# A change to a kernel

A Trainium2 kernel in raw Bass. Each change is traced through the code before it is run; then its result is given, and at the end why.

## The inputs

From the reference program:

~~~python
D_MODEL = 1024
BATCH = 1
SEQ = 1024
DEPTH = 1
DEC_BATCH = 1
DEC_SEQ = 32
PAST_LEN = 1024
CHUNK = 64
D_MIX = D_MODEL
D_RET = D_MIX // 2
H_RET = 4
DK_RET = D_RET // H_RET
DV_RET = DK_RET
D_CONV = D_MIX - D_RET
CONV_W = 3
D_IN = 4 * D_RET + 3 * D_CONV
ROPE_THETA = 10000.0
RMS_EPS = 1e-6
PEER_HEADS = 8
N_KEYS = 128
N_EXPERTS = N_KEYS * N_KEYS
PEER_TOPK = 16
D_KEY = 256
D_KEY_HALF = D_KEY // 2
PEER_BLOCK = 256
kernel_name = "hybrid_retention_shortconv_peer_stream_step"
_drawn_inputs = setup_inputs
def setup_inputs(seed: int = 0) -> dict:
    key = jax.random.key(seed)
    ks = jax.random.split(key, 16)
    nrm = jax.random.normal
    f32 = jnp.float32
    return {
        "x_prompt": nrm(ks[0], (BATCH, SEQ, D_MODEL), f32),
        "x_sample": nrm(ks[1], (DEC_BATCH, DEC_SEQ, D_MODEL), f32),
        "state_ret": nrm(ks[2], (DEPTH, DEC_BATCH, H_RET, DK_RET, DV_RET), f32),
        "state_conv": nrm(ks[3], (DEPTH, DEC_BATCH, CONV_W - 1, D_CONV), f32),
        "norm_mix_g": 1.0 + 0.02 * nrm(ks[4], (DEPTH, D_MODEL), f32),
        "w_in": nrm(ks[5], (DEPTH, D_MODEL, D_IN), f32) * D_MODEL ** -0.5,
        "conv_w": nrm(ks[6], (DEPTH, CONV_W, D_CONV), f32) * CONV_W ** -0.5,
        "w_out": nrm(ks[7], (DEPTH, D_MIX, D_MODEL), f32) * D_MIX ** -0.5,
        "norm_ffn_g": 1.0 + 0.02 * nrm(ks[8], (DEPTH, D_MODEL), f32),
        "peer_wq": nrm(ks[9], (DEPTH, D_MODEL, PEER_HEADS * D_KEY), f32) * D_MODEL ** -0.5,
        "peer_keys1": nrm(ks[10], (DEPTH, PEER_HEADS, N_KEYS, D_KEY_HALF), f32) * D_KEY_HALF ** -0.5,
        "peer_keys2": nrm(ks[11], (DEPTH, PEER_HEADS, N_KEYS, D_KEY_HALF), f32) * D_KEY_HALF ** -0.5,
        "peer_u": nrm(ks[12], (DEPTH, N_EXPERTS, D_MODEL), f32) * D_MODEL ** -0.5,
        "peer_v": nrm(ks[13], (DEPTH, N_EXPERTS, D_MODEL), f32) * PEER_HEADS ** -0.5,
        "norm_final_g": 1.0 + 0.02 * nrm(ks[14], (D_MODEL,), f32),
    }
def setup_inputs(seed=0):
    import zlib
    import numpy as np
    out = dict(_drawn_inputs(seed))
    spreads = {}
    factors = {'norm_ffn_g': 2.89, 'norm_final_g': 2.874}
    for name, (base, spread) in spreads.items():
        noise = np.random.default_rng([zlib.crc32(name.encode()), seed]).standard_normal(out[name].shape)
        drawn = base * np.exp(spread * noise) if base else spread * noise
        out[name] = __import__('jax').numpy.asarray(drawn.astype(out[name].dtype))
    for name, factor in factors.items():
        out[name] = (out[name] * factor).astype(out[name].dtype)
    return out
~~~

## The kernel

This version passes the check below. Parts that the changes do not touch are left out, as marked.

~~~python
from contextlib import ExitStack
import concourse.bass as bass
from concourse import mybir
F32 = mybir.dt.float32
I32 = mybir.dt.int32
U32 = mybir.dt.uint32
ALU = mybir.AluOpType
ACT = mybir.ActivationFunctionType
AX_X = mybir.AxisListType.X
P = 128
D = 1024
KC = D // P
SEQ = 1024
DEC = 32
TOK = SEQ + DEC
TILES = SEQ // P
SAMPLE = TILES
H = 4
RET = H * P
CH = (D - RET) // P
PH = 8
BLK = 2 * PH
NK = 128
TOPK = 16
STEPS = PH * TOPK
QUADS = P // DEC
TOTAL = TILES * STEPS + STEPS // QUADS
RING = 7
BUFFERS = 3
UNIT = 256
# ... lines 31 to 33 left out
LOWEST = -3.0e38
GROUPS = [(0, 1), (2, 3), (4, 5), (6, 7, SAMPLE)]
ORDERS = [(0, 1), (2, 3), (4, 5), (SAMPLE, 6, 7)]
RANK = {t: r for r, t in enumerate(t for order in ORDERS for t in order)}
FIRST = -2 * STEPS
# ... lines 39 to 43 left out
def rows_of(t):
    return P if t < SAMPLE else DEC
def group_of(t):
    return min(t // 2, len(GROUPS) - 1)
def base_of(j):
    return 2 * STEPS * (j - 1)
def width(j):
    return sum(rows_of(t) for t in GROUPS[j])
def column(t):
    return P * (t - GROUPS[group_of(t)][0])
def place(t):
    return ORDERS[group_of(t)].index(t)
def first_use_at(j):
    return base_of(j) + USE_AT[j]
def conv_at(j):
    return first_use_at(j) + USE_EVERY * RET_UNITS * (1 if j == 0 else len(GROUPS[j]))
# ... lines 60 to 78 stand in the diff
    return SCORES.index((h, t))
def pick(h, t):
    return CHOICES.index((h, t))
# ... lines 82 to 87 left out
def keys_at(h, t):
    n = pass_of(h, t)
    return copy_at(n) + 1 + (3 if t == SAMPLE else 7 * PASSES[n][2].index(t))
# ... lines 91 to 96 stand in the diff
def copies_before(slot):
    return sum(1 + (width(p[0]) > 2 * P) for p in PASSES if p[3] < slot)
def copied(n):
    return copies_before(PASSES[n][3] + 1)
def scores_before(slot):
    return sum(keys_at(h, t) < slot for h, t in SCORES)
def turns_before(slot):
    return sum(x[0] < slot for x in TURNS)
def uses_of(j):
    out = []
# ... lines 107 to 113 stand in the diff
    for v in range(CONV_UNITS):
        out.append(("ChB"[v % 3], v, None, conv_at(j) + USE_EVERY * v))
    return sorted(out, key=lambda x: x[3])
USES = [uses_of(j) for j in range(len(GROUPS))]
# ... lines 118 to 123 stand in the diff
    return "act" if by_act else "dve", sum((k in ("ret", "C")) == by_act for k in flat)
def taken_all(j):
    flat = [x[0] for u in USES[:j + 1] for x in u]
    by_act = sum(k in ("ret", "C") for k in flat)
    return by_act, len(flat) - by_act
# ... lines 129 to 148 left out
def layer_kernel(nc, xT, x, w_ret, w_conv, w_out, wq, keysT, uv, g_mix, g_ffn, g_fin, conv_par,
                 ret_state, cos_sin, decay_p, decay_s, edge_p, edge_s, block_decay, ident, sel, iota,
                 y, out_ret_p, out_ret_s, out_conv_p, out_conv_s):
    with ExitStack() as ctx:
        def sb(name, shape, dt=F32):
            return ctx.enter_context(nc.sbuf_tensor(name, shape, dt))
        def sem(name):
            return ctx.enter_context(nc.semaphore(name))
        wide = max(width(j) for j in range(len(GROUPS)))
        ring = sb("ring", [P, RING, 2 * D])
        w_out_sb = sb("w_out_sb", [P, KC, D])
        keys_sb = sb("keys_sb", [P, BLK, NK])
        stream = sb("stream", [P, BUFFERS, 2 * D])
        xn_in = sb("xn_in", [P, KC * wide])
        qkvg = sb("qkvg", [P, 2, 4 * RET])
        conv_out = sb("conv_out", [P, CH, wide])
        conv_tmp = sb("conv_tmp", [P, 2, wide + 4])
# ... lines 166 to 180 left out
        x1 = sb("x1", [P, 2, D])
        xn = sb("xn", [P, 3, D])
        dots = sb("dots", [P, RING])
        weights = sb("weights", [P, RING])
        g_ffn_sb = sb("g_ffn_sb", [P, D])
        g_fin_sb = sb("g_fin_sb", [P, D])
        ident_sb = sb("ident_sb", [P, P])
        iota_sb = sb("iota_sb", [P, TOPK])
        decay_p_sb = sb("decay_p_sb", [P, H, P])
        decay_s_sb = sb("decay_s_sb", [DEC, H, DEC])
        edge_p_sb = sb("edge_p_sb", [P, 2, H])
        edge_s_sb = sb("edge_s_sb", [DEC, 2, H])
# ... lines 193 to 204 stand in the diff
        ret_o = rot[:, 0:H, :]
# ... lines 206 to 212 stand in the diff
        sum_T = [xn[:, t % 3, :].rearrange("p (k t) -> p k t", k=KC) for t in range(TILES + 1)]
        folded_T = xn[:, 0, 0:KC * DEC].rearrange("p (k t) -> p k t", k=KC)
        def xn_of_group(j):
            return xn_in[:, 0:KC * width(j)].rearrange("p (k c) -> p k c", k=KC)
        def xnT_of_group(j):
            return turn[:, 0:KC * width(j)].rearrange("p (k c) -> p k c", k=KC)
        def qk_of(t):
            return qkvg[:, t % 2, 0:2 * RET] if t < SAMPLE else x1[:, 0, :]
        def vg_of(t):
            return qkvg[:, t % 2, 2 * RET:] if t < SAMPLE else xn[:, 0, :]
# ... lines 223 to 228 left out
        def x1_of(t):
            return x1[:, t % 2, :] if t < SAMPLE else xn_in[:, 0:D]
        def xn_of(t):
            return xn[:, t % 3, :] if t < SAMPLE else xn_in[:, D:2 * D]
        def scores_of(t, h):
# ... lines 234 to 239 stand in the diff
        x1_ps = ctx.enter_context(nc.psum_tensor("x1_ps", [P, D], F32))
# ... lines 241 to 247 stand in the diff
            w = pass_width(n)
            return mm[:, PASSES[n][5], s * 2 * P:s * 2 * P + w] if w <= 2 * P else mm[:, s, 0:w]
# ... lines 250 to 256 left out
        def xnT_of_pass(n):
            j, h, tiles = PASSES[n][:3]
            if tiles == (0,):
                return xnT_of_first()
            at = column(tiles[0])
# ... lines 262 to 277 stand in the diff
                                                     sem("qkT_copied"))
        scores_ready, decayed_ready, ret_ready = sem("scores_ready"), sem("decayed_ready"), sem("ret_ready")
        ret_squared, ret_rooted, gated = sem("ret_squared"), sem("ret_rooted"), sem("gated")
        gatedT_ready, gatedT_copied = sem("gatedT_ready"), sem("gatedT_copied")
        wout_done, x1_ready, x1_squared, xn_ready = (sem("wout_done"), sem("x1_ready"), sem("x1_squared"),
                                                     sem("xn_ready"))
        xnT_ready, xnT_copied = sem("xnT_ready"), sem("xnT_copied")
        queried, query_copied, keyed, keyed_copied = (sem("queried"), sem("query_copied"), sem("keyed"),
# ... lines 286 to 288 left out
        quads_idx, quads_gate, quads_xn = sem("quads_idx"), sem("quads_gate"), sem("quads_xn")
        dve_op = sem("dve_op")
        landed = [sem(f"landed{i}") for i in range(RING)]
        slot_free = sem("slot_free")
        dotted, gelu_done, weighed, scaled = sem("dotted"), sem("gelu_done"), sem("weighed"), sem("scaled")
        sum_started, sum_copied, folded, sum_back = (sem("sum_started"), sem("sum_copied"), sem("folded"),
                                                     sem("sum_back"))
# ... lines 296 to 304 stand in the diff
                eng.wait_ge(s, value)
        def advance(programs, slot):
# ... lines 307 to 309 left out
        def started(*generators):
            return [[g, FIRST - 1] for g in generators]
        def bc(ap, axis, n):
            ap = ap.unsqueeze(axis)
# ... lines 314 to 319 stand in the diff
            return g // STEPS, g % STEPS
        def end_of(t):
# ... lines 322 to 324 left out
        def y_before_out(j):
            return max(2 * j - 1, 0)
# ... lines 327 to 343 stand in the diff
                    return pass_end(j) - 1, queried, 2 * (j + 1)
                if kind == "ret" and j == 0:
# ... lines 346 to 349 left out
            def load_stream():
                for i, (_, _, kind, j, n) in enumerate(STREAM):
                    if i < BUFFERS:
                        yield FIRST
                    else:
                        slot, semaphore, count = used(i - BUFFERS)
                        yield slot + 1
                        sp.wait_ge(semaphore, count)
                    dst = stream[:, i % BUFFERS, :]
                    if kind == "ret":
                        sp.dma_start(dst, w_ret[n if j else RING]).then_inc(stream_in[i % BUFFERS], 16)
                    elif kind == "conv":
                        sp.dma_start(dst.rearrange("p (u n) -> p u n", u=2),
                                     w_conv[2 * n:2 * n + 2].rearrange("u p n -> p u n")).then_inc(stream_in[i % BUFFERS], 16)
                    else:
                        sp.dma_start(dst.rearrange("p (b k n) -> p b k n", b=2, k=KC),
# ... lines 366 to 383 stand in the diff
                    yield mix_at(SAMPLE) + 20
                    sp.wait_ge(gated, RANK[SAMPLE] + 1)
                    sp.wait_ge(sum_started, t - 1)
                else:
                    yield base_of(j) + (STEPS + 2 if t % 2 else 12)
# ... lines 389 to 397 stand in the diff
                yield end_of(t) + 8
                sp.wait_ge(y_ready, t + 1)
                sp.dma_start(y[t * P:t * P + n, :], xn[0:n, t % 3, :]).then_inc(y_out[t % 3], 16)
            def store_states():
                j = len(GROUPS) - 1
                yield out_at(SAMPLE)
                sp.wait_ge(tails_ready, 2 * CH)
                sp.dma_start(out_conv_p, new_tail[:, :, 0, :]).then_inc(tails_out, 16)
                sp.dma_start(out_conv_s, new_tail[:, :, 1, :]).then_inc(tails_out, 16)
                yield mix_at(7) + 20
# ... lines 408 to 414 stand in the diff
                advance(programs, slot)
            sp.wait_ge(state_out, 32)
            sp.wait_ge(tails_out, 32)
# ... lines 418 to 420 left out
        def _(pool):
            for g in range(TOTAL):
# ... lines 423 to 428 left out
                if g >= RING:
                    pool.wait_ge(slot_free, g - RING + 1)
                else:
                    pool.wait_ge(projected, use_at(0, "ret", g, 1) + 1)
                rows = idx[:, 1 if t == SAMPLE else t % 4, k:k + 1]
                pool.indirect_dma_start(ring[:, g % RING, :], None, uv,
# ... lines 435 to 460 stand in the diff
                        if unit:
                            act.wait_ge(dve_took, taken(j, q - 1)[1])
                        act.activation(gate_c[:, 0:width(j)], bank[:, 0:width(j)], ACT.Copy).then_inc(act_took, 1)
                        continue
                    n, at = rows_of(t), (unit % 4) * UNIT
                    if unit in (0, 4):
                        wait(act, x1_ready, GROUPS[j][0])
                        if t == SAMPLE:
                            act.wait_ge(sum_started, 5)
                            y_stored(act, 3)
                    dst = qk_of(t) if unit < 4 else vg_of(t)
                    act.activation(dst[0:n, at:at + UNIT], bank[0:n, 0:UNIT], ACT.Copy).then_inc(act_took, 1)
# ... lines 473 to 493 left out
            def out(t):
# ... lines 495 to 497 left out
                act.wait_ge(x1_ready, r + 1)
                if 3 <= t < SAMPLE:
                    y_stored(act, t - 3)
                act.activation(xn_of(t)[0:n, :], x1_of(t)[0:n, :], ACT.Square,
                               accum_out=stat[0:n, 4:5]).then_inc(x1_squared, 1)
                act.wait_ge(x1_squared, 2 * r + 1)
# ... lines 504 to 512 stand in the diff
                for i in range(2):
                    yield slot + 2 + i
                    act.wait_ge(xnT_ready, 2 * c + i + 1)
                    act.activation(dst[:, i * 4:(i + 1) * 4, :],
                                   tp[:, i, :].rearrange("p (h c) -> p h c", h=4)[:, :, 0:n],
                                   ACT.Copy).then_inc(xnT_copied, 1)
# ... lines 519 to 554 left out
            def finish(t):
# ... lines 556 to 562 left out
                act.activation(xn[0:n, t % 3, :], x1_ps[0:n, :], ACT.Square,
                               accum_out=stat[0:n, 6:7]).then_inc(sum_squared, 1)
                act.wait_ge(sum_squared, 2 * t + 1)
# ... lines 566 to 572 stand in the diff
            for slot in range(FIRST, 0):
                advance(programs, slot)
# ... lines 575 to 595 left out
        def _(pe):
            def item_in(kind, j, n, t=None):
                if kind == "ret" and j == 0 and n < RING:
                    pe.wait_ge(ret_in[n], 16)
                    return ring[:, n, :]
                if kind == "ret" and j == 0:
                    n = t
# ... lines 603 to 641 stand in the diff
                        if unit % 2 == 0:
                            item = item_in("conv", j, unit // 2).rearrange("p (u k n) -> p u k n", u=2, k=KC)
                        for k in range(KC):
                            yield slot + k // 3
                            ins = pe.matmul(bank[:, 0:w], item[:, unit % 2, k, :], xnj[:, k, :],
                                            start=(k == 0), stop=(k == KC - 1))
                    ins.then_inc(projected, 1)
# ... lines 649 to 684 left out
            def out(t):
                n, r, j = rows_of(t), RANK[t], group_of(t)
                at = out_at(t)
                for k in range(KC):
                    yield at + k
                    if k == 0:
# ... lines 691 to 693 left out
                        pe.wait_ge(dve_took, taken_all(j)[1])
                        wait(pe, x1_ready, r)
                        wait(pe, y_ready, y_before_out(j))
                    lhsT = gatedT_of(t)[:, k, 0:n] if k < H else conv_out[:, k - H, column(t):column(t) + n]
                    for i in range(2):
                        ins = pe.matmul(x1_ps[0:n, i * 512:(i + 1) * 512], lhsT,
# ... lines 700 to 715 stand in the diff
                for m, (j, h, tiles, slot, pace, _) in enumerate(PASSES):
                    yield slot
                    pe.wait_ge(xnT_copied, 2 * turns_before(slot))
                    if m == 0:
# ... lines 720 to 725 stand in the diff
                        pe.wait_ge(dve_took, by_dve)
                    weight = item_in("wq", m, h).rearrange("p (b k n) -> p b k n", b=2, k=KC)
                    for s in range(2):
                        for k in range(KC):
                            yield slot + (KC * s + k) // pace
                            ins = pe.matmul(query_bank(m, s), weight[:, s, k, :], xnT_of_pass(m)[:, k, :],
# ... lines 732 to 748 left out
            def back(t):
# ... lines 750 to 752 left out
                pe.wait_ge(x1_ready, x1_before_back(t))
                wait(pe, y_ready, t)
# ... lines 755 to 757 left out
                    total_T = folded_T
                for c in range(KC):
# ... lines 760 to 766 stand in the diff
                advance(programs, slot)
            for g in range(TOTAL):
                advance(programs, g)
                t, k = tile_of(g)
                if k == 0:
# ... lines 772 to 778 stand in the diff
                    for c in range(KC):
                        ins = pe.matmul(expert_sum[:, c * P:c * P + n], x1_of(t)[0:n, c * P:(c + 1) * P],
                                        ident_sb[0:n, 0:n], is_transpose=True, start=(c % 4 == 0), stop=False,
                                        skip_group_check=True)
                    ins.then_inc(sum_started, 1)
                pe.wait_ge(scaled, g + 1)
                for c in range(KC):
                    ins = pe.matmul(expert_sum[:, c * P:(c + 1) * P], ring[:, g % RING, D + c * P:D + (c + 1) * P],
# ... lines 787 to 792 left out
        def _(dve):
            done = [0]
            def op(ins):
                ins.then_inc(dve_op, 1)
# ... lines 797 to 819 stand in the diff
                length = prompt + (2 + DEC) * sample
                pieces = [(0, prompt, 0), (prompt, w, 2)] if sample else [(0, w, 0)]
                for c in range(CH):
                    qh, qb = use_at(j, "h", 3 * c + 1), use_at(j, "B", 3 * c + 2)
                    yield USES[j][qh][3] + 4
                    if j == 0 and c == 0:
                        dve.wait_ge(par_in, 16)
# ... lines 827 to 864 left out
            def retention(t):
# ... lines 866 to 871 left out
                qk = qk_of(t)[0:n].rearrange("p (g c) -> p g c", g=2 * H)
                half = P // 2
# ... lines 874 to 889 stand in the diff
                dve.wait_ge(rotated, r + 1)
                op(dve.tensor_tensor(k_dec[0:n], rot[0:n, H:, :], bc(edge[0:n, 1, :], 2, P), ALU.mult))
# ... lines 892 to 894 left out
                dve.tensor_tensor(decayed[0:n, :, 0:n], mm[0:n, 0, :].rearrange("p (h c) -> p h c", h=H)[:, :, 0:n],
                                  decay[:, :, :], ALU.mult).then_inc(decayed_ready, 1)
# ... lines 897 to 921 left out
            def out(t):
# ... lines 923 to 926 left out
                dve.wait_ge(x_in[2 if t == SAMPLE else t % 2], 16 if t == SAMPLE else 16 * (t // 2 + 1))
                x1t = x1_of(t)[0:n, :]
# ... lines 929 to 934 stand in the diff
                                         ALU.mult, ALU.mult).then_inc(xn_ready, 1)
            def best16(values, indices, s, rest, read=None):
# ... lines 937 to 939 left out
                ins = dve.match_replace(rest, values[:, 0:8], s, LOWEST)
# ... lines 941 to 1007 left out
            def finish(t):
# ... lines 1009 to 1014 left out
                    dve.tensor_reduce(folded_T[:, :, :], sums, AX_X, ALU.add).then_inc(folded, 1)
                yield end_of(t) + 5
# ... lines 1017 to 1026 stand in the diff
                advance(programs, slot)
            for g in range(TOTAL):
                t, k = tile_of(g)
# ... lines 1030 to 1045 left out
    half = P // 2
# ... lines 1047 to 1049 left out
    cos_sin = np.stack([np.concatenate([cos, cos], 1), np.concatenate([-sin, sin], 1)], 1)
    lg = np.log1p(-np.exp2(-5.0 - np.arange(H))).astype(f).astype(np.float64)
    scale = P ** -0.5
# ... lines 1053 to 1060 left out
    ds, es, cs = tables(DEC, DEC)
    eye = np.eye(P, dtype=f)
    sel = np.tile(np.eye(DEC, dtype=f), (QUADS, 1))
    iota = np.tile(np.arange(TOPK, dtype=f), (P, 1))
    return dict(cos_sin=cos_sin, decay_p=dp, decay_s=ds, edge_p=ep, edge_s=es, ident=eye, sel=sel, iota=iota), (cp, cs)
# ... lines 1066 to 1074 left out
    w_ret = by_chunk[:, :, 0:4 * RET].reshape(KC, P, -1, UNIT).transpose(2, 1, 0, 3).reshape(-1, P, KC * UNIT)
# ... lines 1076 to 1082 left out
        xT=x.T, x=x, w_ret=w_ret, w_conv=w_conv,
        w_out=a(w_out)[0].reshape(KC, P, D).transpose(1, 0, 2),
        wq=a(peer_wq)[0].reshape(KC, P, BLK, P).transpose(2, 1, 0, 3),
        keysT=keys.transpose(2, 0, 1),
        uv=np.concatenate([a(peer_u)[0], a(peer_v)[0]], 1),
        g_mix=a(norm_mix_g)[0].reshape(KC, P).T,
        g_ffn=np.broadcast_to(a(norm_ffn_g), (P, D)),
        g_fin=np.broadcast_to(a(norm_final_g)[None], (P, D)),
        conv_par=np.concatenate([by_channel(a(conv_w)[0]), by_channel(a(state_conv)[0, 0])], 2),
# ... lines 1092 to 1107 left out
    def conv(v):
        return v.transpose(2, 1, 0).reshape(1, 1, 2, CH * P)
    return (y[None, :SEQ], y[None, SEQ:], ret(r["out_ret_p"]), conv(r["out_conv_p"]),
            ret(r["out_ret_s"]), conv(r["out_conv_s"]))
~~~

## The check

Each version is built for the chip and then run in the instruction-level simulator with its race detector on. The run must end, and the outputs must be finite and agree with the reference within bounds. A version can fail by a data race, a semaphore race, a deadlock, NaN or inf, wrong values, a read of memory that it has not written, or a refusal by the build. The simulator fills memory that was never written with NaN and refuses most reads of bytes that still belong to an earlier tile.

## Change 1, to the kernel above

~~~diff
--- before.py
+++ after.py
@@ -60,19 +60,31 @@
 def mix_at(t):
     j = group_of(t)
     if t == 1:
-        return 1
+        return 4
     return conv_at(j) + (24 if j in (1, 2) else 4) + MIX_EVERY * place(t)
 def out_at(t):
     j = group_of(t)
     return max(mix_at(t) + 22, conv_at(j) + USE_EVERY * CONV_UNITS + 2 + 10 * place(t))
-TURNS = [(out_at(0) + 14, 0, False), (mix_at(1) + 23, 0, True), (out_at(1) + 13, 1, True)]
+def x_turn_at(t):
+    if t < 2:
+        return first_use_at(0) - 4 + 16 * t
+    return first_use_at(group_of(t)) - 10 + 4 * place(t)
+def residual_stays(t):
+    return t < 2 or t in (2, 4)
+TURNS = [(x_turn_at(t), t, "x") for t in RANK]
+TURNS += [(out_at(0) + 14, 0, "first"), (mix_at(1) + 23, 0, "xn"), (out_at(1) + 13, 1, "xn")]
 for j in range(1, len(GROUPS)):
-    TURNS += [(out_at(ORDERS[j][-1]) + 12 + 3 * place(t), t, True) for t in ORDERS[j]]
-PASSES = [(0, 0, (0,), -130, 4, 0), (0, 1, (0,), -124, 4, 0), (0, 2, (0,), 6, 2, 1), (0, 3, (0,), 22, 2, 1)]
-PASSES += [(0, h, (0, 1), 40 + 14 * (h - 4), 2, 0) for h in range(4, PH)]
+    TURNS += [(out_at(ORDERS[j][-1]) + 12 + 3 * place(t), t, "xn") for t in ORDERS[j]]
+TURNS.sort()
+def x_turn(t):
+    return [x[1:] for x in TURNS].index((t, "x"))
+def last_turn_at(j):
+    return max(x[0] for x in TURNS if group_of(x[1]) == j and x[2] == "xn")
+PASSES = [(0, 0, (0,), -130, 4, 0), (0, 1, (0,), -106, 4, 0), (0, 2, (0,), 12, 3, 1), (0, 3, (0,), 22, 2, 1)]
+PASSES += [(0, h, (0, 1), 43 + 14 * (h - 4), 3, 0) for h in range(4, PH)]
 PASSES += [(0, h, (1,), 96 + 7 * h, 3, 0) for h in range(4)]
 for j in range(1, len(GROUPS)):
-    PASSES += [(j, h, GROUPS[j], TURNS[RANK[ORDERS[j][-1]] + 1][0] + 5 + 15 * h, 2, 0) for h in range(PH)]
+    PASSES += [(j, h, GROUPS[j], last_turn_at(j) + 5 + 15 * h, 2, 0) for h in range(PH)]
 SCORES = [(h, t) for _, h, tiles, *_ in PASSES for t in tiles]
 CHOICES = [c for c in SCORES if c[1] != SAMPLE] + [c for c in SCORES if c[1] == SAMPLE]
 def score(h, t):
@@ -91,6 +103,8 @@
 def scores_at(h, t):
     return keys_at(h, t) + (1 if PASSES[pass_of(h, t)][4] > 2 else 2)
 def choose_at(h, t):
+    if (h, t) == (1, 0):
+        return 0
     return choose_at(PH - 1, t - 1) + 7 * (h + 1) if t == SAMPLE else scores_at(h, t) + 1
 def passes_before(slot):
     return sum(p[3] < slot for p in PASSES)
@@ -107,7 +121,7 @@
     for u in range(RET_UNITS):
         if j == 0:
             out.append(("ret", u, 0, first_use_at(0) + USE_EVERY * u))
-            out.append(("ret", u, 1, -118 + 4 * (u - 1) if u else out_at(0) + 9))
+            out.append(("ret", u, 1, [out_at(0) + 9, -118, -114, -110, 0, 1, 2, 3][u]))
             continue
         for i, t in enumerate(GROUPS[j]):
             out.append(("ret", u, t, first_use_at(j) + USE_EVERY * (u * len(GROUPS[j]) + i)))
@@ -118,6 +132,13 @@
 USES_BEFORE = [sum(len(u) for u in USES[:j]) for j in range(len(GROUPS) + 1)]
 def use_at(j, kind, unit, t=None):
     return [x[:3] for x in USES[j]].index((kind, unit, t))
+def bank_index(j, q):
+    return q % 3 if j == 0 and USES[0][q][3] < 0 else 0
+def bank_before(j, q):
+    return max((p for p in range(q) if bank_index(j, p) == bank_index(j, q)), default=None)
+def taken_at(slot):
+    kinds = [x[0] in ("ret", "C") for x in USES[0] if x[3] < slot]
+    return sum(kinds), len(kinds) - sum(kinds)
 def taken(j, q):
     flat = [x[0] for u in USES[:j] for x in u] + [x[0] for x in USES[j][:q + 1]]
     by_act = flat[-1] in ("ret", "C")
@@ -193,12 +214,11 @@
         cs_sb = sb("cs_sb", [P, 2, P])
         state_p = sb("state_p", [P, H, P])
         state_s = sb("state_s", [P, H, P])
-        ones = sb("ones", [P, P])
         eps_sb = sb("eps_sb", [P, 1])
         g_mix_sb = sb("g_mix_sb", [P, KC])
         par = sb("par", [P, CH, 5])
         new_tail = sb("new_tail", [P, CH, 2, 2])
-        stat = sb("stat", [P, 8])
+        stat = sb("stat", [P, 10])
         rot = turn[:, 0:D].rearrange("p (g c) -> p g c", g=2 * H)
         swap = turn[:, D:2 * D].rearrange("p (g c) -> p g c", g=2 * H)
         qkT = swap
@@ -206,7 +226,6 @@
         gate_c = conv_tmp[:, 0, :]
         conv_y = conv_tmp[:, 0, :]
         taps = conv_tmp[:, 1, :]
-        rstd = conv_tmp[:, 0, 0:wide]
         pairs = pairs_left[:, 0, :].rearrange("p (i j) -> p i j", i=TOPK)
         left = pairs_left[:, 1, :]
         hot = pairs_left[:, :, :].rearrange("p a b -> p (a b)")
@@ -234,6 +253,12 @@
             if t < SAMPLE:
                 return scores[:, :, :]
             return qkvg[:, 0, h * 2 * NK:(h + 1) * 2 * NK].rearrange("p (s k) -> p s k", s=2)
+        def cs_of(t):
+            return state_s[:, 0:2, :] if t == 1 else cs_sb[:, :, :]
+        def x_hat_of(t):
+            return qk_of(t)
+        def x_of(t):
+            return x1[:, t % 2, :] if residual_stays(t) else qk_of(t)
         def state_of(t):
             return state_p if t < SAMPLE else state_s
         expert_sum = ctx.enter_context(nc.psum_tensor("expert_sum", [P, D], F32))
@@ -241,7 +266,8 @@
         tp = ctx.enter_context(nc.psum_tensor("tp", [P, 2, 512], F32))
         mm = ctx.enter_context(nc.psum_tensor("mm", [P, 2, 512], F32))
         def bank_of(j, q):
-            return expert_sum[:, 0:512] if j == 0 and q % 2 else mm[:, 1, :]
+            b = bank_index(j, q)
+            return expert_sum[:, (b - 1) * 512:b * 512] if b else mm[:, 1, :]
         def pass_width(n):
             return sum(rows_of(t) for t in PASSES[n][2])
         def query_bank(n, s):
@@ -262,16 +288,17 @@
             return xnT_of_group(j)[:, :, at:at + pass_width(n)]
         consts_in, w_out_in, keys_in, par_in, g_mix_in = (sem("consts_in"), sem("w_out_in"), sem("keys_in"),
                                                           sem("par_in"), sem("g_mix_in"))
-        eps_set, tail_set, ones_set = sem("eps_set"), sem("tail_set"), sem("ones_set")
-        xT_in = sem("xT_in")
+        ident_in, g_ffn_in, g_fin_in = sem("ident_in"), sem("g_ffn_in"), sem("g_fin_in")
+        eps_set, root_table = sem("eps_set"), sem("root_table")
+        x_ahead_in = [sem("x_ahead_in0"), sem("x_ahead_in1"), sem("x_ahead_in2")]
         ret_in = [sem(f"ret_in{u}") for u in range(RING)]
         stream_in = [sem(f"stream_in{b}") for b in range(BUFFERS)]
         x_in = [sem("x_in0"), sem("x_in1"), sem("x_in2")]
-        cs_in = sem("cs_in")
+        cs_in, cs_second_in = sem("cs_in"), sem("cs_second_in")
         state_in = sem("state_in")
         state_out = sem("state_out")
         tails_ready, tails_out = sem("tails_ready"), sem("tails_out")
-        squared, summed, rooted, normed = sem("squared"), sem("summed"), sem("rooted"), sem("normed")
+        x_squared, x_scaled = sem("x_squared"), sem("x_scaled")
         projected, act_took, dve_took = sem("projected"), sem("act_took"), sem("dve_took")
         TAKEN = dict(act=act_took, dve=dve_took)
         silu_done, rotated, qkT_ready, qkT_copied = (sem("silu_done"), sem("rotated"), sem("qkT_ready"),
@@ -296,9 +323,8 @@
         sum_squared, sum_stat, y_ready = sem("sum_squared"), sem("sum_stat"), sem("y_ready")
         y_out = [sem("y_out0"), sem("y_out1"), sem("y_out2")]
         CONSTS = [
-            (ident_sb[:, :], ident), (iota_sb[:, :], iota),
-            (decay_p_sb[:, :, :], decay_p), (decay_s_sb[:, :, :], decay_s), (edge_p_sb[:, :, :], edge_p),
-            (edge_s_sb[:, :, :], edge_s), (g_ffn_sb[:, :], g_ffn), (g_fin_sb[:, :], g_fin),
+            (edge_p_sb[:, :, :], edge_p), (decay_p_sb[:, :, :], decay_p), (iota_sb[:, :], iota),
+            (edge_s_sb[:, :, :], edge_s), (decay_s_sb[:, :, :], decay_s),
         ]
         def wait(eng, s, value):
             if value > 0:
@@ -314,6 +340,13 @@
             shape = list(ap.shape)
             shape[axis] = n
             return ap.broadcast_to(shape)
+        def x_loaded(eng, t):
+            if residual_stays(t):
+                eng.wait_ge(x_in[t % 2], 16 * (t // 2 + 1))
+            elif t == SAMPLE:
+                eng.wait_ge(x_ahead_in[2], 16)
+            else:
+                eng.wait_ge(x_ahead_in[t % 2], 16 * (t // 2) if t % 2 else 16)
         def y_stored(eng, t):
             eng.wait_ge(y_out[t % 3], 16 * (t // 3 + 1))
         def tile_of(g):
@@ -327,17 +360,29 @@
         block = ctx.enter_context(nc.Block())
         @block.sync
         def _(sp):
-            def load_xT(j):
-                yield max(first_use_at(j) - 26, FIRST)
-                wait(sp, projected, USES_BEFORE[j])
-                at = P * GROUPS[j][0]
-                for k in range(KC):
-                    sp.dma_start(xn_of_group(j)[:, k, :],
-                                 xT[k * P:(k + 1) * P, at:at + width(j)]).then_inc(xT_in, 16)
-                if j == 0:
-                    sp.dma_start(g_mix_sb[:, :], g_mix).then_inc(g_mix_in, 16)
-                    for u in range(RING):
-                        sp.dma_start(ring[:, u, :], w_ret[u]).then_inc(ret_in[u], 16)
+            def load_first():
+                yield FIRST
+                sp.dma_start(x1[:, 0, :], x[0:P, :]).then_inc(x_in[0], 16)
+                for u in range(RING):
+                    sp.dma_start(ring[:, u, :], w_ret[u]).then_inc(ret_in[u], 16)
+                    if u == 1:
+                        sp.dma_start(x1[:, 1, :], x[P:2 * P, :]).then_inc(x_in[1], 16)
+                    if u == 3:
+                        sp.dma_start(cs_sb[:, :, :], cos_sin[0:P, :, :]).then_inc(cs_in, 16)
+                        for dst, src in CONSTS:
+                            sp.dma_start(dst, src).then_inc(consts_in, 16)
+                        sp.dma_start(par[:, :, :], conv_par).then_inc(par_in, 16)
+            def load_x_ahead(t):
+                n, j = rows_of(t), group_of(t)
+                yield first_use_at(j) - 22
+                if residual_stays(t):
+                    sp.wait_ge(sum_started, t - 1)
+                    sp.dma_start(x1_of(t), x[t * P:(t + 1) * P, :]).then_inc(x_in[0], 16)
+                    return
+                sp.wait_ge(x1_ready, GROUPS[j][0])
+                if t == SAMPLE:
+                    sp.wait_ge(sum_started, 5)
+                sp.dma_start(x_of(t)[0:n, :], x[t * P:t * P + n, :]).then_inc(x_ahead_in[2 if t == SAMPLE else t % 2], 16)
             def used(i):
                 kind, j, n = STREAM[i][2:]
                 if kind == "wq":
@@ -366,18 +411,20 @@
                                      wq[2 * n:2 * n + 2].rearrange("b p k n -> p b k n")).then_inc(stream_in[i % BUFFERS], 16)
             def load_consts():
                 yield FIRST + 1
-                sp.dma_start(par[:, :, :], conv_par).then_inc(par_in, 16)
-                for dst, src in CONSTS:
-                    sp.dma_start(dst, src).then_inc(consts_in, 16)
+                sp.dma_start(w_out_sb[:, :, :], w_out).then_inc(w_out_in, 16)
+                sp.dma_start(g_ffn_sb[:, :], g_ffn).then_inc(g_ffn_in, 16)
+                sp.dma_start(keys_sb[:, :, :], keysT).then_inc(keys_in, 16)
+                sp.dma_start(cs_of(1), cos_sin[P:2 * P, :, :]).then_inc(cs_second_in, 16)
+                sp.dma_start(g_fin_sb[:, :], g_fin).then_inc(g_fin_in, 16)
+                yield base_of(1) + STEPS
+                sp.wait_ge(rotated, 2)
                 sp.dma_start(state_s[:, :, :], ret_state).then_inc(state_in, 16)
-                sp.dma_start(w_out_sb[:, :, :], w_out).then_inc(w_out_in, 16)
-                sp.dma_start(keys_sb[:, :, :], keysT).then_inc(keys_in, 16)
             def load_x(t):
                 n, j = rows_of(t), group_of(t)
                 rows = slice(t * P, t * P + n)
-                if j == 0:
-                    yield FIRST + 2
-                elif t == SAMPLE:
+                if residual_stays(t):
+                    return
+                if t == SAMPLE:
                     yield conv_at(j) + USE_EVERY * CONV_UNITS
                     sp.wait_ge(projected, USES_BEFORE[j + 1])
                 elif t == 6:
@@ -389,9 +436,11 @@
                     sp.wait_ge(sum_started, t - 1)
                 sp.dma_start(x1_of(t)[0:n, :], x[rows, :]).then_inc(x_in[2 if t == SAMPLE else t % 2], 16)
             def load_cs(t):
+                if t < 2:
+                    return
                 n, r = rows_of(t), place(t)
                 yield mix_at(t) - (16 if r else 10)
-                wait(sp, rotated, RANK[t])
+                sp.wait_ge(rotated, RANK[t])
                 sp.dma_start(cs_sb[0:n, :, :], cos_sin[t * P:t * P + n, :, :]).then_inc(cs_in, 16)
             def store_y(t):
                 n = rows_of(t)
@@ -408,7 +457,8 @@
                 sp.wait_ge(gated, TILES + 1)
                 sp.dma_start(out_ret_p, state_p[:, :, :]).then_inc(state_out, 16)
                 sp.dma_start(out_ret_s, state_s[:, :, :]).then_inc(state_out, 16)
-            programs = started(*[load_xT(j) for j in range(4)], load_stream(), load_consts(),
+            programs = started(load_first(), load_stream(), load_consts(),
+                               *[load_x_ahead(t) for t in RANK if t >= 2],
                                *[load_x(t) for t in range(TILES + 1)],
                                *[load_cs(t) for t in RANK], *[store_y(t) for t in range(TILES + 1)], store_states())
             for slot in range(FIRST, LAST + 1):
@@ -435,26 +485,31 @@
                                         bass.IndirectOffsetOnAxis(ap=rows, axis=0)).then_inc(landed[g % RING], 16)
         @block.scalar
         def _(act):
-            def norm(j):
-                w = width(j)
-                for k in range(KC):
-                    yield first_use_at(j) - 24 + 3 * k // 2
-                    if k == 0:
-                        act.wait_ge(xT_in, 16 * KC * (j + 1))
-                    if k >= 2:
-                        act.wait_ge(summed, KC * j + k - 1)
-                    act.activation(conv_tmp[:, k % 2, 0:w], xn_of_group(j)[:, k, :], ACT.Square).then_inc(squared, 1)
-                yield first_use_at(j) - 10
-                act.wait_ge(summed, KC * (j + 1))
-                if j == 0:
-                    act.wait_ge(eps_set, 1)
-                act.activation(rstd[:, 0:w], mm[:, 1, 0:w], ACT.Sqrt, bias=eps_sb[:, :],
-                               scale=1.0 / D).then_inc(rooted, 1)
+            act.dma_start(ident_sb[:, :], ident).then_inc(ident_in, 16)
+            act.dma_start(g_mix_sb[:, :], g_mix).then_inc(g_mix_in, 16)
+            act.wait_ge(eps_set, 1)
+            act.activation(stat[:, 8:9], eps_sb[:, :], ACT.Sqrt).then_inc(root_table, 1)
+            def norm(t):
+                n, r = rows_of(t), RANK[t]
+                yield x_turn_at(t) - 3
+                x_loaded(act, t)
+                wait(act, x1_ready, GROUPS[group_of(t)][0])
+                if t == SAMPLE:
+                    y_stored(act, 3)
+                if r == 0:
+                    act.wait_ge(root_table, 1)
+                else:
+                    act.wait_ge(x_scaled, 2 * r)
+                act.activation(vg_of(t)[0:n, :], x_of(t)[0:n, :], ACT.Square,
+                               accum_out=stat[0:n, 8:9]).then_inc(x_squared, 1)
+                act.wait_ge(x_squared, 2 * r + 1)
+                act.activation(stat[0:n, 8:9], stat[0:n, 8:9], ACT.Sqrt, bias=eps_sb[0:n, :],
+                               scale=1.0 / D).then_inc(x_squared, 1)
             def projection(j):
                 for q, (kind, unit, t, slot) in enumerate(USES[j]):
                     if kind not in ("ret", "C"):
                         continue
-                    yield slot + 4
+                    yield slot if slot in range(4) else slot + 4
                     act.wait_ge(projected, USES_BEFORE[j] + q + 1)
                     bank = bank_of(j, q)
                     if kind == "C":
@@ -504,9 +559,11 @@
                 act.activation(stat[0:n, 4:5], stat[0:n, 4:5], ACT.Sqrt, bias=eps_sb[0:n, :],
                                scale=1.0 / D).then_inc(x1_squared, 1)
             def turn_round(c):
-                slot, t, grouped = TURNS[c]
+                slot, t, of = TURNS[c]
                 n = rows_of(t)
-                if grouped:
+                if of == "x":
+                    return
+                if of == "xn":
                     dst = xnT_of_group(group_of(t))[:, :, column(t):column(t) + n]
                 else:
                     dst = xnT_of_first()
@@ -566,7 +623,7 @@
                 act.activation(stat[0:n, 6:7], stat[0:n, 6:7], ACT.Sqrt, bias=eps_sb[0:n, :],
                                scale=1.0 / D).then_inc(sum_squared, 1)
             programs = started(*[finish(t) for t in range(TILES + 1)],
-                               *[stage(j) for j in range(4) for stage in (norm, projection)],
+                               *[norm(t) for t in RANK], *[projection(j) for j in range(4)],
                                *[stage(t) for t in RANK for stage in (retention, out)],
                                *[turn_round(c) for c in range(len(TURNS))],
                                queries(), score_copies(), exponentials(), quads())
@@ -603,39 +660,29 @@
                 i = ITEM[kind, j, n]
                 pe.wait_ge(stream_in[i % BUFFERS], 16 * (i // BUFFERS + 1))
                 return stream[:, i % BUFFERS, :]
-            def norm(j):
-                w = width(j)
-                for k in range(KC):
-                    yield first_use_at(j) - 23 + 3 * k // 2
-                    if k == 0:
-                        if j == 0:
-                            pe.wait_ge(ones_set, 1)
-                        else:
-                            by_act, by_dve = taken_all(j - 1)
-                            pe.wait_ge(act_took, by_act)
-                            pe.wait_ge(dve_took, by_dve)
-                            pe.wait_ge(query_copied, copied(max(m for m, p in enumerate(PASSES) if p[5] == 1)))
-                    pe.wait_ge(squared, KC * j + k + 1)
-                    pe.matmul(mm[:, 1, 0:w], ones[:, :], conv_tmp[:, k % 2, 0:w], start=(k == 0),
-                              stop=(k == KC - 1)).then_inc(summed, 1)
             def projection(j):
                 xnj = xn_of_group(j)
                 w = width(j)
-                banks = 2 if j == 0 else 1
                 for q, (kind, unit, t, slot) in enumerate(USES[j]):
                     yield slot
-                    if q == 0:
-                        pe.wait_ge(normed, KC * (j + 1))
-                    if q >= banks:
-                        who, count = taken(j, q - banks)
+                    before = bank_before(j, q)
+                    if before is not None:
+                        who, count = taken(j, before)
                         pe.wait_ge(TAKEN[who], count)
+                    elif j:
+                        by_act, by_dve = taken_all(j - 1)
+                        pe.wait_ge(act_took, by_act)
+                        pe.wait_ge(dve_took, by_dve)
+                        pe.wait_ge(query_copied, copied(max(m for m, p in enumerate(PASSES) if p[5] == 1)))
                     bank = bank_of(j, q)
                     if kind == "ret":
                         if t == GROUPS[j][0] or j == 0:
                             weight = item_in("ret", j, unit, t).rearrange("p (k n) -> p k n", k=KC)
                         n, at = rows_of(t), column(t)
                         for k in range(KC):
-                            yield slot + k // 3
+                            yield slot if slot in range(4) else slot + k // 3
+                            if k in (0, KC // 2):
+                                pe.wait_ge(xnT_copied, 2 * x_turn(t) + 1 + k // (KC // 2))
                             ins = pe.matmul(bank[0:n, 0:UNIT], xnj[:, k, at:at + n], weight[:, k, :],
                                             start=(k == 0), stop=(k == KC - 1))
                     else:
@@ -700,16 +747,25 @@
                                         w_out_sb[:, k, i * 512:(i + 1) * 512], start=(k == 0), stop=(k == KC - 1))
                 ins.then_inc(wout_done, 1)
             def turn_round(c):
-                slot, t, _ = TURNS[c]
+                slot, t, of = TURNS[c]
                 n = rows_of(t)
+                src = x_hat_of(t) if of == "x" else xn_of(t)
                 yield slot
-                pe.wait_ge(xn_ready, RANK[t] + 1)
+                if c == 0:
+                    pe.wait_ge(ident_in, 16)
+                if of != "x":
+                    pe.wait_ge(xn_ready, RANK[t] + 1)
                 wait(pe, xnT_copied, 2 * c)
                 wait(pe, keyed_copied, scores_before(slot))
+                retained = [r for t0, r in RANK.items() if mix_at(t0) + 15 <= slot]
+                if retained:
+                    pe.wait_ge(ret_squared, max(retained) + 1)
                 for i in range(2):
                     yield slot + i
+                    if of == "x":
+                        pe.wait_ge(x_scaled, 2 * RANK[t] + i + 1)
                     for k in range(4 * i, 4 * i + 4):
-                        ins = pe.transpose(tp[:, i, k % 4 * P:k % 4 * P + n], xn_of(t)[0:n, k * P:(k + 1) * P],
+                        ins = pe.transpose(tp[:, i, k % 4 * P:k % 4 * P + n], src[0:n, k * P:(k + 1) * P],
                                            ident_sb[0:n, 0:n])
                     ins.then_inc(xnT_ready, 1)
             def queries():
@@ -720,6 +776,10 @@
                         pe.wait_ge(keys_in, 16)
                     else:
                         pe.wait_ge(query_copied, copied(m - 1))
+                    if j == 0:
+                        by_act, by_dve = taken_at(slot)
+                        pe.wait_ge(act_took, by_act)
+                        pe.wait_ge(dve_took, by_dve)
                     if pass_width(m) > 2 * P:
                         by_act, by_dve = taken_all(j)
                         pe.wait_ge(act_took, by_act)
@@ -760,7 +820,7 @@
                     ins = pe.transpose(x1_ps[0:n, c * P:(c + 1) * P], total_T[:, c, :], ident_sb[:, :])
                 ins.then_inc(sum_back, 1)
             programs = started(*[back(t) for t in range(TILES + 1)],
-                               *[stage(j) for j in range(4) for stage in (norm, projection)],
+                               *[projection(j) for j in range(4)],
                                *[stage(t) for t in RANK for stage in (retention, out)],
                                *[turn_round(c) for c in range(len(TURNS))], queries(), scoring())
             for slot in range(FIRST, 0):
@@ -772,7 +832,7 @@
                     n = rows_of(t)
                     pe.wait_ge(xn_ready, RANK[t] + 1)
                     if t == 0:
-                        by_act, by_dve = taken_all(0)
+                        by_act, by_dve = taken_at(0)
                         pe.wait_ge(act_took, by_act)
                         pe.wait_ge(dve_took, by_dve)
                     wait(pe, sum_copied, t)
@@ -797,23 +857,28 @@
                 done[0] += 1
             def settle():
                 dve.wait_ge(dve_op, done[0])
-            dve.memset(ones[:, :], 1.0).then_inc(ones_set, 1)
             dve.memset(eps_sb[:, :], EPS).then_inc(eps_set, 1)
             op(dve.memset(state_p[:, :, :], 0.0))
             op(dve.memset(new_tail[:, :, 0, :], 0.0))
-            def norm(j):
-                w = width(j)
-                yield first_use_at(j) - 9
-                dve.wait_ge(rooted, j + 1)
-                op(dve.reciprocal(rstd[:, 0:w], rstd[:, 0:w]))
+            def norm(t):
+                n, r, j, c = rows_of(t), RANK[t], group_of(t), x_turn(t)
+                yield x_turn_at(t) - 1
+                dve.wait_ge(x_squared, 2 * r + 2)
+                op(dve.reciprocal(stat[0:n, 9:10], stat[0:n, 8:9]))
                 settle()
-                if j == 0:
-                    dve.wait_ge(g_mix_in, 16)
-                for k in range(KC):
-                    yield first_use_at(j) - 8 + k // 3
-                    xk = xn_of_group(j)[:, k, :]
-                    dve.scalar_tensor_tensor(xk, xk, g_mix_sb[:, k:k + 1], rstd[:, 0:w],
-                                             ALU.mult, ALU.mult).then_inc(normed, 1)
+                for i in range(2):
+                    cols = slice(i * D // 2, (i + 1) * D // 2)
+                    dve.tensor_scalar(x_hat_of(t)[0:n, cols], x_of(t)[0:n, cols], stat[0:n, 9:10], None,
+                                      ALU.mult).then_inc(x_scaled, 1)
+                for i in range(2):
+                    yield x_turn_at(t) + 2 + i
+                    if r == 0 and i == 0:
+                        dve.wait_ge(g_mix_in, 16)
+                    wait(dve, projected, USES_BEFORE[j])
+                    dve.wait_ge(xnT_ready, 2 * c + i + 1)
+                    dve.tensor_tensor(xn_of_group(j)[:, i * 4:(i + 1) * 4, column(t):column(t) + n],
+                                      tp[:, i, :].rearrange("p (h c) -> p h c", h=4)[:, :, 0:n],
+                                      bc(g_mix_sb[:, i * 4:(i + 1) * 4], 2, n), ALU.mult).then_inc(xnT_copied, 1)
             def conv(j):
                 w, sample = width(j), SAMPLE in GROUPS[j]
                 prompt = w - DEC * sample
@@ -874,16 +939,20 @@
                 yield at
                 if r == 0:
                     dve.wait_ge(consts_in, 16 * len(CONSTS))
-                dve.wait_ge(cs_in, 16 * (r + 1))
+                if r == 1:
+                    dve.wait_ge(cs_second_in, 16)
+                else:
+                    dve.wait_ge(cs_in, 16 * max(r, 1))
+                cs = cs_of(t)
                 dve.wait_ge(act_took, taken(j, use_at(j, "ret", 3, t))[1])
                 wait(dve, queried, 2 * passes_before(at))
                 wait(dve, gatedT_ready, r)
-                op(dve.tensor_tensor(rot[0:n], qk, bc(cs_sb[0:n, 0, :], 1, 2 * H), ALU.mult))
+                op(dve.tensor_tensor(rot[0:n], qk, bc(cs[0:n, 0, :], 1, 2 * H), ALU.mult))
                 op(dve.tensor_tensor(swap[0:n, :, 0:half], qk[:, :, half:P],
-                                     bc(cs_sb[0:n, 1, 0:half], 1, 2 * H), ALU.mult))
+                                     bc(cs[0:n, 1, 0:half], 1, 2 * H), ALU.mult))
                 yield at + 1
                 op(dve.tensor_tensor(swap[0:n, :, half:P], qk[:, :, 0:half],
-                                     bc(cs_sb[0:n, 1, half:P], 1, 2 * H), ALU.mult))
+                                     bc(cs[0:n, 1, half:P], 1, 2 * H), ALU.mult))
                 settle()
                 dve.tensor_tensor(rot[0:n], rot[0:n], swap[0:n], ALU.add).then_inc(rotated, 1)
                 yield at + 3
@@ -929,6 +998,8 @@
                 dve.tensor_tensor(x1t, x1t, x1_ps[0:n, :], ALU.add).then_inc(x1_ready, 1)
                 yield at + 11
                 dve.wait_ge(x1_squared, 2 * r + 2)
+                if r == 0:
+                    dve.wait_ge(g_ffn_in, 16)
                 op(dve.reciprocal(stat[0:n, 5:6], stat[0:n, 4:5]))
                 settle()
                 dve.scalar_tensor_tensor(xn_of(t)[0:n, :], x1t, stat[0:n, 5:6], g_ffn_sb[0:n, :],
@@ -1017,10 +1088,12 @@
                 dve.wait_ge(sum_squared, 2 * t + 2)
                 dve.reciprocal(stat[0:n, 7:8], stat[0:n, 6:7]).then_inc(sum_stat, 1)
                 dve.wait_ge(sum_stat, t + 1)
+                if t == 0:
+                    dve.wait_ge(g_fin_in, 16)
                 dve.scalar_tensor_tensor(xn[0:n, t % 3, :], x1_ps[0:n, :], stat[0:n, 7:8], g_fin_sb[0:n, :],
                                          ALU.mult, ALU.mult).then_inc(y_ready, 1)
             programs = started(*[finish(t) for t in range(TILES + 1)],
-                               *[stage(j) for j in range(4) for stage in (norm, conv)],
+                               *[norm(t) for t in RANK], *[conv(j) for j in range(4)],
                                *[stage(t) for t in RANK for stage in (retention, out)],
                                choices(), gates(), quads())
             for slot in range(FIRST, 0):
~~~

### Trace

**Step 1. The hunks, in order.**
- Schedule: `mix_at(1)` becomes 4. `TURNS` gains an "x" entry per tile, is sorted, and `PASSES` slots and paces move.
- `choose_at(1, 0)` becomes 0, and units 4 to 7 of the tile 1 "ret" uses get new slots.
- `bank_index`, `bank_before` and `taken_at` put group 0's uses before slot 0 on three banks: `mm[:,1]` and both halves of `expert_sum`.
- Buffers: `ones` and `rstd` go, `stat` grows to 10 columns. `cs_of(1)` lies in `state_s`; `x_hat_of` and `x_of` lie in `qkvg` or `x1`.
- Semaphores: `xT_in`, `squared`, `summed`, `rooted`, `normed`, `tail_set` and `ones_set` go. `ident_in`, `g_ffn_in`, `g_fin_in`, `root_table`, `x_ahead_in`, `cs_second_in`, `x_squared` and `x_scaled` come.
- SP: `load_first`, `load_x_ahead`, and reordered constants.
- ACT: two DMAs, a table warm-up, and a per-tile `norm`.
- PE: `norm` goes; `projection` loses `normed` and waits on `xnT_copied` in its "ret" branch; `turn_round` and `queries` gain waits.
- DVE: a per-tile `norm` scales x, then copies `tp` times `g_mix_sb` into `xn_in`.

**Step 2. Load counts.** Do the waits in `x_loaded` match the loads? `x_in[0]` is raised by tiles 0, 2, 4, 6, giving 16, 32, 48, 64, and tile 4 waits 16*(4//2+1) = 48. `x_in[1]` is raised by tiles 1, 3, 5, 7. `x_ahead_in[1]` is raised by 3, 5, 7, with waits 16, 32, 48; `x_ahead_in[0]` is raised only by 6 and its wait is 16; the sample has its own. They agree. For `cs_in`, rank 0 waits 16, rank 1 uses `cs_second_in`, and rank 2 waits 32 after two loads. The line `16 * max(r, 1)` is right.

**Step 3. Constants.** Does each reader still wait? `ident_sb` is first read at c = 0, behind `pe.wait_ge(ident_in, 16)`. `g_ffn_sb` and `g_fin_sb` have waits at r == 0 and t == 0, and later reads follow on DVE. `state_s` holds the second rotation table until `sp.wait_ge(rotated, 2)` lets the real state overwrite it. That wait closes the reuse.

**Step 4. The statistic.** ACT writes `stat[:,8:9]` in the warm-up, and r = 0 waits `root_table` 1. Square raises `x_squared` to 2r+1, ACT waits for that, and Sqrt raises it to 2r+2, for which DVE waits. For r ≥ 1, `act.wait_ge(x_scaled, 2 * r)` keeps the next Square behind the reciprocal's read. The reciprocal's result passes `settle()` before its use as a scalar operand, which the Trainium skill's page "VectorE: DVE Perf Modes" says is needed. This chain holds.

**Step 5. x̂ over `qkvg`.** Can ACT's projection write `qk_of(0)` while PE still transposes x̂ from it? The first take waits `projected` 1. That product's k = 4 matmul waits `xnT_copied` 2, which follows `xnT_ready` 2, hence both transposes. For tile 3, the load into `qk_of(3)` waits `x1_ready` 2, so tile 1's retention is over. No overlap here.

**Step 6. `xn_in`, writer and readers.** DVE writes columns `column(t):column(t)+n`, two halves per tile, each raising `xnT_copied`; before that it waits `projected` at `USES_BEFORE[j]`, so the earlier group's readers are finished. In group 0, `xn_of_group(0)` is [P, 8, 256]: tile 0 fills columns 0–127 (`xnT_copied` 1, 2) and tile 1 fills 128–255 (3, 4).

On the read side, the "ret" branch has `pe.wait_ge(xnT_copied, 2 * x_turn(t) + 1 + k // (KC // 2))`. For t = 0 this is 1, then 2; for t = 1 it is 3, then 4. The "else" branch, the convolution, is
`ins = pe.matmul(bank[:, 0:w], item[:, unit % 2, k, :], xnj[:, k, :], ...)`
with w = 256. It reads both tiles' columns and has no `xnT_copied` wait. The old `pe.wait_ge(normed, KC * (j + 1))` at q == 0 covered it and is removed. The question is whether something earlier on PE has already waited for 4.

**Step 7. Order of uses in group 0.** Tile 0's eight "ret" uses start at `first_use_at(0)`, spaced by USE_EVERY; the convolution starts at `conv_at(0) = first_use_at(0) + 8*USE_EVERY`. Tile 1's unit 0 is at `out_at(0) + 9`, and `out_at(0)` is at least `conv_at(0) + USE_EVERY*CONV_UNITS + 2`, so every convolution use sorts before it. Units 1 to 3 of tile 1 are at -118 and later. The pass at -130 takes tile 0's transposed xn, whose turn is at `out_at(0) + 14`, so `out_at(0)` lies below -144 and the convolution precedes those units too. No tile 1 "ret" use stands before q = 8, the first "C". For j ≥ 1 the last tile's "ret" uses all precede the convolution, so only group 0 is open.

**Step 8. Other paths to q = 8.** PE's turn c = 1 (tile 1, slot `first_use_at(0) + 12`) waits `xnT_copied` 2 and `x_scaled` 3 and 4. Those precede DVE's copies out of `tp`; they do not follow them. Turn c = 2, which waits 4, is at `out_at(0) + 14`, after the convolution. PE retention of tile 0 begins at `conv_at(0) + 7`, while q = 8's last matmuls are at `conv_at(0) + 2`.

The bank wait for q = 8: 8 % 3 = 2, and the previous user is q = 5, a "ret" taken by ACT, so the wait is on `act_took`. Could ACT carry DVE's progress? ACT's tile 0 takes wait `projected`; `wait(act, x1_ready, 0)` emits nothing; `norm(1)` waits `x_scaled` 2, from tile 0. None sees `xnT_copied` 3 or 4. The weight wait `stream_in` comes from an SP DMA: the first three items load unconditionally, and later ones follow `used`, whose printed line gives a PE counter. q = 9 and 10 wait for q = 6 and 7, again ACT takes. q = 12 is the first whose bank was taken by DVE.

So q = 8 reads `xn_in[:, k, 128:256]` with nothing ordering it after DVE's writes of those bytes. The slots set them apart in issue order on different queues only; the Trainium skill's big-picture page says engines run in parallel and synchronise only through semaphores. This is an unordered write and read of SBUF.

**Step 9. Remaining places.** Could the build refuse first? `tensor_scalar` with a [P,1] scalar and `tensor_tensor` with one PSUM input are legal on VectorE, and `bc(g_mix_sb[:, ...], 2, n)` gives [P, 4, n]. The three banks: at g = 0 PE waits `taken_at(0)` before reusing `expert_sum`; uses at slots 0–3 take `mm[:,1]`, where `bank_before` finds the previous user. `queries` gains the matching `taken_at(slot)`. For the sample, `y_stored(act, 3)` and `sum_started` 5 protect `xn[:,0]` and `x1[:,0]`; the value of USE_AT[3], which sets ACT's order against `finish(3)`, is left out.

**Step 10. Weighing.** One fault stands: group 0's first convolution product reads tile 1's half of `xn_in` without a wait on tile 1's copies, and it lies on every schedule near the start. Values may well come out right by timing, since roughly a dozen or more slots separate the two, but an ordering check should report it. Deadlock over the hidden slots is only possible. The forecast is a data race between DVE's `xn_in` write and PE's convolution read.

Verdict before the run: it fails with a data race (chance of passing: 10 in 100).

### Result

The version failed with a data race.

~~~text
RaceCondition: Single-core race (core 0)
READ(xn_in) without proper synchronization with prior op WRITE(xn_in) which is DVE instruction #12, but this READ is only synchronized with DVE instructions through #11.
Prior Instruction I-24768 : DVE TensorTensor wait:S[xnT_ready]>=3 out=[dt.float32@xn_in_set+128:[[2304, 128], [256, 4], [1, 128]]] in=[dt.float32@tp_set:[[1024, 128], [1, 512]], dt.float32@g_mix_sb_set:[[8, 128], [1, 4], [0, 128]]] op=AluOpType.mult  update:S[xnT_copied]++1
Current Instruction I-12000 :  PE Matmult wait:S[stream_in1]>=16 out=[dt.float32@expert_sum_set+512:[[1024, 128], [1, 256]]] in=[dt.float32@xn_in_set:[[2304, 128], [1, 256]], dt.float32@stream_set+2048:[[6144, 128], [1, 128]]] start_tensor_calc=True stop_tensor_calc=False tile_size=(128, 128) tile_position=(0, 0) 
~~~

## Trying a fix

Steps 6 to 8 found this: DVE #12 writes `xn_in` from column 128 after `xnT_ready` 3, tile 1's first half. The PE Matmult into `expert_sum` at 512 reads 256 columns, synchronised only through #11. The convolution must wait for every tile's two copies.

~~~diff
--- before.py
+++ after.py
@@ -687,4 +687,6 @@
                                             start=(k == 0), stop=(k == KC - 1))
                     else:
+                        if unit == 0:
+                            pe.wait_ge(xnT_copied, 2 * max(x_turn(i) for i in GROUPS[j]) + 2)
                         if unit % 2 == 0:
                             item = item_in("conv", j, unit // 2).rearrange("p (u k n) -> p u k n", u=2, k=KC)
~~~

In group 0 the new wait is for 4, so both halves of tiles 0 and 1 stand in `xn_in` before PE reads all 256 columns. PE likely issues turn 1 before this wait, so no cycle is expected. Later groups repeat a count their "ret" uses already awaited. The remaining risk is a second race in buffers moved by the change, hidden until now by this early failure. Chance of passing: 77 in 100.

The patched version passed the check.

The run confirms the cure: with a count of 4 awaited at `unit == 0`, the race is gone and the check passes; the patched version was not run on a chip. For k below 4 a count of 3 would do, so the patch gives up only the overlap of tile 1's second copy with those first convolution matmuls. The forecast's order of turn 1 before the wait is borne out by the first run's message: PE was already synchronised through DVE #11, tile 1's second scaling, for which PE waits in turn c = 1.

## Why change 1 failed

The deciding rule is the message's ordering rule, and the architecture page of the Trainium skill agrees: engines synchronise only through semaphores. Before the change, `pe.wait_ge(normed, KC * (j + 1))` at `q == 0` covered every projection matmul that reads `xn_in`. A chip is exposed as well, since a late DVE would let PE read old bytes; no run here shows how often.

The trace in hindsight. The trace's forecast of a data race was right. Step 8 decided it by following PE's waits up to q = 8. Its remark that turn c = 1 waits `x_scaled` 3 and 4 explains the message's "through #11": PE had seen tile 1's scalings, which come before the copies.

Step 10's gap of "roughly a dozen or more slots" rests on USE_EVERY, which is left out; the copies stand at `first_use_at(0)` + 14 and + 15. Step 8's remark on later weight items rests on one printed branch of `used`; the message's `stream_in1` at 16 shows that q = 8 takes item 1, one of the three that load unconditionally. Step 9 left USE_AT[3] open; the patched version keeps that code and passes, which settles it for the check.

To carry over. When one whole-buffer wait is replaced by finer waits per tile, list every reader of the buffer, and check that a reader spanning several tiles is ordered, by its own wait or by an earlier one, after every write of the bytes that it reads. A wait on a step before the write does not cover the write.
